# A change to a kernel

A Trainium2 kernel in Tile for eight cores. Each change is traced through the code before it is run; then its result is given, and at the end why.

## The inputs

From the reference program:

~~~python
D_MODEL = 1024
BATCH = 1
SEQ = 2048
DEPTH = 1
HEAD_DIM = D_MODEL // 16
ATTN_HEADS = 6
ATTN_WIDTH = ATTN_HEADS * HEAD_DIM
ATTN_PATTERNS = ((128, 1), (512, 4), (2048, 16))
HEADS_PER_PATTERN = ATTN_HEADS // len(ATTN_PATTERNS)
CONV_GROUPS = 4
CONV_WIDTH = CONV_GROUPS * HEAD_DIM
CONV_TAPS = 31
LRU_HEADS = 6
LRU_WIDTH = LRU_HEADS * HEAD_DIM
LRU_CONV_TAPS = 4
LRU_C = 8.0
MIX_WIDTH = ATTN_WIDTH + CONV_WIDTH + LRU_WIDTH
D_FF = 4 * D_MODEL
RMS_EPS = 1e-6
LN_EPS = 1e-5
Q0 = 0
K0 = Q0 + ATTN_WIDTH
V0 = K0 + ATTN_WIDTH
CA0 = V0 + ATTN_WIDTH
CG0 = CA0 + CONV_WIDTH
LG0 = CG0 + CONV_WIDTH
LX0 = LG0 + LRU_WIDTH
IN_COLS = LX0 + LRU_WIDTH
kernel_name = "hymba_style_conv_dilattn_rglru_block"
_drawn_inputs = setup_float32
def setup_float32(seed: int = 0) -> dict:
    key = jax.random.key(0)
    ks = jax.random.split(key, 20)
    n = jax.random.normal
    f32 = jnp.float32
    x = n(ks[0], (BATCH, SEQ, D_MODEL), f32)
    norm1_g = 1.0 + 0.02 * n(ks[1], (DEPTH, D_MODEL), f32)
    w_in = n(ks[2], (DEPTH, D_MODEL, IN_COLS), f32) * D_MODEL ** -0.5
    conv_dw_w = n(ks[3], (DEPTH, CONV_TAPS, CONV_WIDTH), f32) * CONV_TAPS ** -0.5
    conv_dw_b = 0.02 * n(ks[4], (DEPTH, CONV_WIDTH), f32)
    conv_ln_g = 1.0 + 0.02 * n(ks[5], (DEPTH, CONV_WIDTH), f32)
    conv_ln_b = 0.02 * n(ks[6], (DEPTH, CONV_WIDTH), f32)
    lru_conv_w = n(ks[7], (DEPTH, LRU_CONV_TAPS, LRU_WIDTH), f32) * LRU_CONV_TAPS ** -0.5
    lru_conv_b = 0.02 * n(ks[8], (DEPTH, LRU_WIDTH), f32)
    blk = LRU_WIDTH // LRU_HEADS
    lru_wa = n(ks[9], (DEPTH, LRU_HEADS, blk, blk), f32) * blk ** -0.5
    lru_ba = 0.02 * n(ks[10], (DEPTH, LRU_WIDTH), f32)
    lru_wx = n(ks[11], (DEPTH, LRU_HEADS, blk, blk), f32) * blk ** -0.5
    lru_bx = 0.02 * n(ks[12], (DEPTH, LRU_WIDTH), f32)
    a_c = jax.random.uniform(ks[13], (DEPTH, LRU_WIDTH), f32, 0.9, 0.999)
    a0 = a_c ** (1.0 / LRU_C)
    lru_lambda = jnp.log(a0) - jnp.log1p(-a0)
    w_out = n(ks[14], (DEPTH, MIX_WIDTH, D_MODEL), f32) * MIX_WIDTH ** -0.5
    norm2_g = 1.0 + 0.02 * n(ks[15], (DEPTH, D_MODEL), f32)
    w_up = n(ks[16], (DEPTH, D_MODEL, D_FF), f32) * D_MODEL ** -0.5
    w_down = n(ks[17], (DEPTH, D_FF, D_MODEL), f32) * D_FF ** -0.5
    final_g = 1.0 + 0.02 * n(ks[18], (D_MODEL,), f32)
    return {"x": x, "norm1_g": norm1_g, "w_in": w_in, "conv_dw_w": conv_dw_w, "conv_dw_b": conv_dw_b,
            "conv_ln_g": conv_ln_g, "conv_ln_b": conv_ln_b, "lru_conv_w": lru_conv_w, "lru_conv_b": lru_conv_b,
            "lru_wa": lru_wa, "lru_ba": lru_ba, "lru_wx": lru_wx, "lru_bx": lru_bx, "lru_lambda": lru_lambda,
            "w_out": w_out, "norm2_g": norm2_g, "w_up": w_up, "w_down": w_down, "final_g": final_g}
def setup_float32(seed=0):
    import zlib
    import numpy as np
    out = dict(_drawn_inputs(seed))
    spreads = {}
    factors = {'norm1_g': 5.126,
     'conv_dw_b': 31.836,
     'conv_ln_g': 59.464,
     'conv_ln_b': 64.0,
     'lru_ba': 21.866,
     'lru_bx': 43.41,
     'norm2_g': 10.456,
     'final_g': 25.334,
     'lru_conv_b': 5.156}
    for name, (base, spread) in spreads.items():
        noise = np.random.default_rng([zlib.crc32(name.encode()), seed]).standard_normal(out[name].shape)
        drawn = base * np.exp(spread * noise) if base else spread * noise
        out[name] = __import__('jax').numpy.asarray(drawn.astype(out[name].dtype))
    for name, factor in factors.items():
        out[name] = (out[name] * factor).astype(out[name].dtype)
    return out
def setup_inputs():
    return {k: jnp.asarray(v).astype(jnp.bfloat16) for k, v in setup_float32(0).items()}
~~~

## The kernel

This version passes the check below.

~~~python
import numpy as np
import ml_dtypes
import concourse.bass as bass
import concourse.tile as tile
from concourse import mybir
from concourse.dve_ops import TENSOR_TENSOR_REDUCE_ADD_MIN
from concourse.libnrt import PhysicalAddress, get_dma_mask_from_physical, logical_to_physical_core_id
from concourse.kernels.custom_comms.mesh import (
    tile_mesh_allgather_device,
    tile_mesh_alltoall_device,
)
BF = mybir.dt.bfloat16
F32 = mybir.dt.float32
ACT = mybir.ActivationFunctionType
ALU = mybir.AluOpType
AX = mybir.AxisListType
GROUPS = [list(range(8))]
BIG = 1.0e30
D = 1024
def input_shard_spec():
    return {}
def _tables():
    p = np.arange(128)
    ident = np.eye(128, dtype=np.float32)
    nat = (p % 16) * 8 + p // 16
    perm = np.zeros((128, 128), np.float32)
    perm[p, nat] = 1.0
    def neg(dist, ok):
        return np.where(ok, -dist, -BIG).astype(np.float32)
    kk = np.arange(256)
    d1 = nat[:, None] + 128 - kk[None, :]
    t1 = np.zeros((2, 128, 2, 256), np.float32)
    for later in range(2):
        for a in range(2):
            t1[later, :, a] = neg(d1, (d1 >= 0) & (d1 <= 128) & ((kk >= 128) | (later + a > 0)))
    base = lambda a: 256 * (p % 8) + 128 * a + 8 * (p // 8)
    own = 8 * np.arange(256)
    t3 = np.zeros((128, 2, 256), np.float32)
    t2 = np.zeros((2, 128, 2, 512), np.float32)
    for a in range(2):
        dt = base(a)[:, None] - own[None, :]
        t3[:, a] = neg(dt // 16, (dt >= 0) & (dt % 16 == 0))
        for half in range(2):
            shift = 4 if half == 0 else -4
            d = np.concatenate([dt, dt - shift], axis=1)
            t2[half, :, a] = neg(d // 4, (d >= 0) & (d <= 512))
    flags = np.zeros((8, 128, 10), np.float32)
    for c in range(8):
        flags[c, :, 0] = -BIG if c == 0 else 0.0
        flags[c, :, 1] = 0.0 if c == 0 else 1.0
        if c > 0:
            flags[c, :, 2 + c - 1] = 1.0
    slopes = 2.0 ** (-8.0 * np.arange(1, 7) / 6)
    s = [float(slopes[h] * (1, 4, 16)[h // 2]) for h in range(6)]
    qs = np.zeros((128, 3), np.float32)
    for h in range(6):
        qs[(h % 2) * 64 : (h % 2) * 64 + 64, h // 2] = 0.125 / s[h]
    return ident, perm, t1, t2, t3, flags, s, qs
def kernel(tc, ins, outs):
    nc = tc.nc
    out = outs[0]
    bf = lambda a: np.ascontiguousarray(a).astype(ml_dtypes.bfloat16)
    ident_n, perm_n, t1_n, t2_n, t3_n, flags_n, slope, qs_n = _tables()
    i_ident = nc.inline_tensor(bf(ident_n), "c_ident")
    packed = np.concatenate(
        [perm_n, t3_n.reshape(128, 512)], axis=1
    )
    i_pack = nc.inline_tensor(bf(packed), "c_pack")
    i_id32 = nc.inline_tensor(bf(np.tile(np.eye(32, dtype=np.float32), (4, 1))), "c_idsmall")
    i_t1 = nc.inline_tensor(bf(t1_n), "c_tone")
    i_t2 = nc.inline_tensor(bf(t2_n), "c_ttwo")
    flags_n = np.concatenate([flags_n, np.broadcast_to(qs_n, (8, 128, 3))], axis=2)
    i_flags = nc.inline_tensor(np.ascontiguousarray(flags_n), "c_flags")
    x = ins["x"][0]
    w_in = ins["w_in"][0].rearrange("(k p) c -> p k c", p=128)
    w_out = ins["w_out"][0].rearrange("(k p) c -> p k c", p=128)
    w_up = ins["w_up"][0].rearrange("(k p) f -> p k f", p=128)
    w_down = ins["w_down"][0].rearrange("(f p) d -> p f d", p=128)
    pid = nc.sync.partition_id()
    from contextlib import ExitStack
    es = ExitStack()
    with es:
        P = lambda name, bufs=1, **k: es.enter_context(tc.tile_pool(name=name, bufs=bufs, **k))
        cp = P("const")
        wp = P("weights", 6)
        keep = P("keep")
        sm_ = P("small", 4)
        mes = ExitStack()
        es.callback(mes.close)
        M = lambda name, bufs=1, **k: mes.enter_context(tc.tile_pool(name=name, bufs=bufs, **k))
        xp = M("xraw", 5)
        wk = M("work", 2)
        big = M("big")
        pp = P("psum", 1, space=bass.MemoryType.PSUM)
        BANKS = {"z": 4, "S": 2}
        def bank(dtype=F32, tag="z"):
            return pp.tile([128, 512 if dtype == F32 else 1024], dtype, name=f"bank_{tag}", tag=tag, bufs=BANKS[tag])
        turned = pp.tile([128, 2, 512], BF, name="turned")
        summed = pp.tile([128, 4, 128], F32, name="summed")
        ident = cp.tile([128, 128], BF, name="ident")
        rows1 = cp.tile([11, 128], BF, name="rows1")
        nc.scalar.dma_start(rows1[0:8, :], ins["norm1_g"][0].rearrange("(a b) -> a b", b=128))
        nc.scalar.dma_start(rows1[8:11, :], ins["lru_lambda"][0].rearrange("(a b) -> a b", b=128))
        nc.scalar.dma_start(ident[:], i_ident[:])
        rows2 = cp.tile([76, 128], BF, name="rows2")
        nc.gpsimd.memset(rows2[:], 0.0)
        nc.gpsimd.dma_start(rows2[0:62, :], ins["conv_dw_w"][0].rearrange("k (t b) -> (k t) b", b=128))
        nc.gpsimd.dma_start(rows2[64:76, :], ins["lru_conv_w"][0].rearrange("k (t b) -> (k t) b", b=128))
        id32 = cp.tile([128, 32], BF, name="id32")
        nc.gpsimd.dma_start(id32[:], i_id32[:])
        xs_view = x.rearrange("(a p r) d -> r a p d", a=2, r=8)
        xn_view = x.rearrange("(b p) d -> b p d", p=128)
        def load_x(kind, a, dst=None):
            t = dst if dst is not None else xp.tile([128, D], BF, name="xr")
            if kind == "own":
                nc.sync.dma_start(t[:], xs_view[bass.ds(pid, 1), a][0])
            elif kind == "oth":
                nc.sync.dma_start(t[:], xs_view[bass.ds((pid + 4) % 8, 1), a][0])
            else:
                nc.sync.dma_start(t[:], xn_view[bass.ds((pid * 2 + (15 + a)) % 16, 1)][0])
            return t
        x_keep = [keep.tile([128, D], BF, name=f"xk{a}") for a in range(2)]
        xr_nat = [load_x("nat", 0)]
        xr_nat += [load_x("nat", 1 + a, x_keep[a]) for a in range(2)]
        manual = ExitStack()
        es.callback(manual.close)
        E = mybir.EngineType
        manual.enter_context(tc.manual_schedule(engines={E.PE, E.Activation, E.DVE, E.Pool}))
        ones = cp.tile([128, 128], BF, name="ones")
        nc.vector.memset(ones[:], 1.0 / 256)
        minus = cp.tile([128, 128], BF, name="minus")
        nc.vector.memset(minus[:], -1.0 / 256)
        uc2 = big.tile([128, 2, 292], BF, name="uc2")
        lneps = cp.tile([128, 1], F32, name="lneps")
        nc.vector.memset(lneps[:], 1e-5)
        nhalf = cp.tile([128, 2], F32, name="nhalf")
        nc.vector.memset(nhalf[:], -0.5)
        wab = cp.tile([128, 2, 3, 128], BF, name="wab")
        nc.vector.memset(wab[:], 0.0)
        nc.vector.memset(uc2[:, :, 288:292], 0.0)
        centre = cp.tile([128, 128], BF, name="centre")
        nc.vector.tensor_tensor(centre[:], ident[:], ones[:], ALU.subtract)
        ps = bank(BF)
        nc.tensor.transpose(ps[:, 0:11], rows1[:], ident[0:11, 0:11])
        g1c = cp.tile([128, 11], F32, name="g1c")
        nc.vector.tensor_copy(g1c[:], ps[:, 0:11])
        der = cp.tile([128, 32], F32, name="der")
        hba, hbx, sp, nsp, hlg, hlb = (slice(0, 3), slice(3, 6), slice(6, 9), slice(9, 12), slice(12, 14), slice(14, 16))
        dc = lambda s, i: der[:, s.start + i : s.start + i + 1]
        lam = g1c[:, 8:11]
        tmpc = cp.tile([128, 16], F32, name="tmpc")
        nc.vector.tensor_scalar(tmpc[:, 0:3], lam, -1.0, 0.0, ALU.mult, ALU.max)
        nc.vector.tensor_scalar(tmpc[:, 3:6], lam, 1.0, 0.0, ALU.mult, ALU.max)
        nc.vector.tensor_tensor(tmpc[:, 6:9], tmpc[:, 0:3], tmpc[:, 3:6], ALU.add)
        nc.scalar.activation(tmpc[:, 6:9], tmpc[:, 6:9], ACT.Exp, scale=-1.0)
        ps = bank(BF)
        nc.tensor.transpose(ps[:, 0:76], rows2[:], ident[0:76, 0:76])
        hcw = cp.tile([128, 64], BF, name="hcw")
        nc.vector.tensor_scalar_mul(hcw[:], ps[:, 0:64], 0.5)
        rw = cp.tile([128, 12], BF, name="rw")
        nc.vector.tensor_copy(rw[:], ps[:, 64:76])
        ps = bank()
        for g in range(8):
            taps = hcw[:].rearrange("p (q s t) -> p t s q", q=8, s=4)[:, g // 4]
            for s_ in range(4):
                nc.tensor.matmul(
                    ps[s_ * 32 : s_ * 32 + 32, g * 8 : g * 8 + 8],
                    ident[:, (g % 4) * 32 : (g % 4) * 32 + 32],
                    taps[:, s_, :],
                    start=True,
                    stop=True,
                    tile_position=(0, s_ * 32),
                )
        wc4 = cp.tile([128, 64], BF, name="wc4")
        nc.vector.tensor_copy(wc4[:], ps[:, 0:64])
        dcw = big.tile([128, 64, 32], BF, name="dcw")
        drw = cp.tile([128, 12, 128], BF, name="drw")
        def conv_taps(i):
            sl = slice(i * 16, i * 16 + 16)
            nc.vector.tensor_tensor(
                dcw[:, sl, :],
                id32[:].unsqueeze(1).broadcast_to([128, 16, 32]),
                wc4[:, sl].unsqueeze(2).broadcast_to([128, 16, 32]),
                ALU.mult,
            )
        def lru_taps(i):
            sl = slice(i * 4, i * 4 + 4)
            nc.vector.tensor_tensor(
                drw[:, sl, :],
                ident[:].unsqueeze(1).broadcast_to([128, 4, 128]),
                rw[:, sl].unsqueeze(2).broadcast_to([128, 4, 128]),
                ALU.mult,
            )
        rows = [cp.tile([n, 128], BF, name=f"rows_{n}") for n in (9, 14)]
        cols = cp.tile([128, 24], F32, name="cols")
        col = {}
        starts = (0, 9)
        fold = lambda nm: ins[nm][0].rearrange("(a b) -> a b", b=128)
        params = [
            ("rb", 3, fold("lru_conv_b")),
            ("ba", 3, fold("lru_ba")),
            ("bx", 3, fold("lru_bx")),
            ("cb", 2, fold("conv_dw_b")),
            ("lg", 2, fold("conv_ln_g")),
            ("lb", 2, fold("conv_ln_b")),
            ("g2", 8, fold("norm2_g")),
        ]
        def load_rows(some, part):
            at = 0
            for nm, n, src in some:
                nc.gpsimd.dma_start(rows[part][at : at + n, :], src)
                col[nm] = starts[part] + at
                at += n
        def turn_rows(part):
            n = (9, 14)[part]
            ps = bank(BF)
            nc.tensor.transpose(ps[:, 0:n], rows[part][:], ident[0:n, 0:n])
            nc.vector.tensor_copy(cols[:, starts[part] : starts[part] + n], ps[:, 0:n])
        def halve(s_, nm):
            n = s_.stop - s_.start
            nc.vector.tensor_scalar_mul(der[:, s_], cols[:, col[nm] : col[nm] + n], 0.5)
        load_rows(params[:3], 0)
        C = lambda nm, i=0: cols[:, col[nm] + i : col[nm] + i + 1]
        w_qk = wp.tile([128, 8, 768], BF, name="w_qk", tag="w")
        w_vc = wp.tile([128, 8, 896], BF, name="w_vc", tag="w")
        w_lr = wp.tile([128, 8, 768], BF, name="w_lr", tag="w")
        nc.sync.dma_start(w_lr[:, :, 384:768], w_in[:, :, 2048:2432])
        flags = cp.tile([128, 13], F32, name="flags")
        nc.sync.dma_start(flags[:], i_flags[bass.ds(pid, 1)][0])
        qs = flags[:, 10:13]
        xr_own = [load_x("own", a) for a in range(2)]
        for g, nm in enumerate(("lru_wa", "lru_wx")):
            for e in range(2):
                o = e * 64
                nc.sync.dma_start(
                    wab[o : o + 64, g, :, o : o + 64], ins[nm][0].rearrange("(t e) i o -> e i t o", e=2)[e]
                )
        nc.sync.dma_start(w_qk[:, :, 0:384], w_in[:, :, 0:384])
        nc.sync.dma_start(w_qk[:, :, 384:768], w_in[:, :, 384:768])
        pack = cp.tile([128, 640], BF, name="pack")
        nc.sync.dma_start(pack[:], i_pack[:])
        perm = pack[:, 0:128]
        tb3 = pack[:, 128:640].rearrange("p (a k) -> p a k", a=2)
        nc.sync.dma_start(w_vc[:, :, 0:384], w_in[:, :, 768:1152])
        xr_oth = [load_x("oth", a) for a in range(2)]
        nc.sync.dma_start(w_vc[:, :, 384:896], w_in[:, :, 1152:1664])
        tb2 = cp.tile([128, 2, 512], BF, name="tb2")
        nc.sync.dma_start(tb2[:], i_t2[bass.ds(pid // 4, 1)][0])
        tb1 = cp.tile([128, 2, 256], BF, name="tb1")
        nc.sync.dma_start(tb1[:], i_t1[bass.ds((pid + 7) // 8, 1)][0])
        nc.sync.dma_start(w_lr[:, :, 0:384], w_in[:, :, 1664:2048])
        w_o = wp.tile([128, 8, D], BF, name="w_o", tag="w")
        nc.sync.dma_start(w_o[:], w_out)
        w_u = []
        for j in range(4):
            t = wp.tile([128, 8, 1024], BF, name=f"w_u{j}", tag="w")
            nc.sync.dma_start(t[:], w_up[:, :, j * 1024 : (j + 1) * 1024])
            w_u.append(t)
        gf = cp.tile([128, D], BF, name="gf")
        nc.sync.dma_start(gf[:], ins["final_g"][:].partition_broadcast(128))
        xT = big.tile([128, 8, 896], BF, name="xT")
        def rstd_of(ssq, eps=1e-6):
            v = sm_.tile([128, 1], F32, name="msq")
            r = sm_.tile([128, 1], F32, name="rstd")
            nc.gpsimd.tensor_scalar(v[:], ssq, 1.0 / D, eps, ALU.mult, ALU.add)
            nc.gpsimd.tensor_tensor(r[:], v[:], nhalf[:, 0:1], ALU.pow)
            return r
        def norm_of(xr):
            junk = wk.tile([128, D], BF, name="junk", bufs=1)
            ssq = sm_.tile([128, 1], F32, name="ssq")
            nc.scalar.activation(junk[:], xr[:], ACT.Square, accum_out=ssq[:])
            return xr, rstd_of(ssq[:])
        def scaled(xr, r):
            xn = wk.tile([128, D], BF, name="xn", bufs=4)
            nc.vector.tensor_scalar_mul(xn[:], xr[:], r[:])
            return xn
        def flip(xn):
            ps = bank(BF)
            for k in range(8):
                nc.tensor.transpose(ps[:, k * 128 : (k + 1) * 128], xn[:, k * 128 : (k + 1) * 128], ident[:])
            return ps
        def settle(ps, c0):
            nc.vector.tensor_tensor(
                xT[:, :, c0 : c0 + 128],
                ps[:].rearrange("p (k t) -> p k t", k=8),
                g1c[:, 0:8].unsqueeze(2).broadcast_to([128, 8, 128]),
                ALU.mult,
            )
        def zT(w, c0, x0, n):
            ps = bank()
            for k in range(8):
                nc.tensor.matmul(ps[:, 0:n], w[:, k, c0 : c0 + 128], xT[:, k, x0 : x0 + n], start=k == 0, stop=k == 7)
            return ps
        def ztok(w, c0, n, x0):
            ps = bank()
            for k in range(8):
                nc.tensor.matmul(ps[:, 0:n], xT[:, k, x0 : x0 + 128], w[:, k, c0 : c0 + n], start=k == 0, stop=k == 7)
            return ps
        qT = [big.tile([128, 256], BF, name=f"qT{g}") for g in range(3)]
        kT = [big.tile([128, n], BF, name=f"kT{g}") for g, n in ((0, 384), (1, 512), (2, 256))]
        v_own = [big.tile([128, 256], BF, name=f"vo{a}") for a in range(2)]
        v_oth = [big.tile([128, 128], BF, name=f"vx{a}") for a in range(2)]
        v_nat = [big.tile([128, 128], BF, name=f"vn{a}") for a in range(3)]
        def make_q(g):
            ps = zT(w_qk, g * 128, 0 if g else 640, 256)
            if g:
                o_, i_ = qT[g][:].rearrange("p (a m s) -> p s a m", a=2, s=8), ps[:, 0:256].rearrange("p (s a m) -> p s a m", s=8, a=2)
            else:
                o_, i_ = qT[0][:].rearrange("p (a r m) -> p a m r", a=2, r=8), ps[:, 0:256].rearrange("p (a m r) -> p a m r", a=2, r=8)
            nc.scalar.activation(o_, i_, ACT.Identity, scale=qs[:, g : g + 1])
        def make_k(g, x0, n, o=0):
            ps = zT(w_qk, 384 + g * 128, x0, n)
            nc.scalar.copy(kT[g][:, o : o + n], ps[:, 0:n])
        def make_v(dst, c0, n, x0):
            ps = ztok(w_vc, c0, n, x0)
            nc.scalar.copy(dst[:], ps[:, 0:n])
        Y1 = big.tile([128, 2, 68], F32, name="Y1")
        Y23 = big.tile([128, 2, 2, 68], F32, name="Y23")
        Yr = big.tile([128, 2, 2, 68], F32, name="Yr")
        class Unit:
            n_out = 0
            def __init__(self, g, a, h, keys, vals, tb, Y):
                self.n = len(U)
                self.g, self.a, self.h, self.keys, self.vals, self.tb, self.Y = g, a, h, keys, vals, tb, Y
                self.W, self.lo = len(vals) * 128, h * 64
            def scores(self):
                g, W, h, lo, Y = self.g, self.W, self.h, self.lo, self.Y
                S = bank(tag="S")
                nc.tensor.matmul(
                    S[:, 0:W],
                    qT[g][lo : lo + 64, self.a * 128 : (self.a + 1) * 128],
                    kT[g][lo : lo + 64, self.keys : self.keys + W],
                    start=True,
                    stop=True,
                )
                nc.vector.custom_op(
                    TENSOR_TENSOR_REDUCE_ADD_MIN,
                    out=S[:, 0:W],
                    in0=S[:, 0:W],
                    in1=self.tb,
                    s0=3.0e38,
                    s1=-slope[2 * g + h],
                    accum_out=Y[:, 66 + h : 67 + h],
                )
                self.pr = wk.tile([128, 512], BF, name="pr", bufs=3)
                nc.scalar.activation(
                    self.pr[:, 0:W],
                    S[:, 0:W],
                    ACT.Exp,
                    scale=-1.0,
                    bias=Y[:, 66 + h : 67 + h],
                    accum_out=Y[:, 64 + h : 65 + h],
                )
            def turn(self):
                pt = turned[:, self.n % 2, :]
                for b in range(self.W // 128):
                    nc.tensor.transpose(pt[:, b * 128 : (b + 1) * 128], self.pr[:, b * 128 : (b + 1) * 128], ident[:])
                self.pT = wk.tile([128, 512], BF, name="pT", bufs=3)
                nc.vector.tensor_copy(self.pT[:, 0 : self.W], pt[:, 0 : self.W])
            def values(self):
                if self.h == 0:
                    Unit.n_out += 1
                O, lo, vals = summed[:, Unit.n_out % 4, :], self.lo, self.vals
                for b, v in enumerate(vals):
                    nc.tensor.matmul(
                        O[:, lo : lo + 64],
                        self.pT[:, b * 128 : (b + 1) * 128],
                        v[:, lo : lo + 64],
                        start=b == 0,
                        stop=b == len(vals) - 1,
                    )
                if self.h == 1:
                    nc.scalar.copy(self.Y[:, 0:64].bitcast(BF), O[:, 0:128])
        U = []
        for a in range(2):
            for h in range(2):
                U.append(Unit(2, a, h, 0, [v_own[0][:, 128:256], v_own[1][:, 128:256]], tb3[:, a, :], Y23[:, a, 1, :]))
        for a in range(2):
            for h in range(2):
                vals = [v_own[0][:, 0:128], v_own[1][:, 0:128], v_oth[0][:], v_oth[1][:]]
                U.append(Unit(1, a, h, 0, vals, tb2[:, a, :], Y23[:, a, 0, :]))
        for a in range(2):
            for h in range(2):
                U.append(Unit(0, a, h, a * 128, [v_nat[a][:], v_nat[a + 1][:]], tb1[:, a, :], Y1[:, a, :]))
        def step(i):
            if i >= 3:
                U[i - 3].values()
            if 2 <= i <= len(U) + 1:
                U[i - 2].turn()
            if i < len(U):
                U[i].scores()
        mixT = keep.tile([128, 8, 256], BF, name="mixT")
        xr = big.tile([128, 3, 260], BF, name="xrl")
        u = big.tile([128, 3, 256], BF, name="ul")
        av = big.tile([128, 3, 256], F32, name="av")
        bv = big.tile([128, 3, 256], F32, name="bv")
        gg = big.tile([128, 3, 256], BF, name="gg")
        carry = big.tile([128, 6], F32, name="carry")
        every = big.tile([128, 8, 6], F32, name="every")
        sumr = big.tile([128, 3], F32, name="sumr")
        q2 = big.tile([128, 3, 256], F32, name="q2")
        hh = q2
        wv = big.tile([128, 3, 256], BF, name="wv")
        def lru_in(t):
            ps = zT(w_lr, 384 + t * 128, 636, 260)
            nc.scalar.copy(xr[:, t, :], ps[:, 0:260])
            nc.vector.tensor_scalar(xr[:, t, 0:4], xr[:, t, 0:4], flags[:, 1:2], None, ALU.mult)
        def lru_conv(t):
            ps = bank()
            for k in range(4):
                nc.tensor.matmul(ps[:, 0:256], drw[:, k * 3 + t, :], xr[:, t, 1 + k : 257 + k], start=k == 0, stop=k == 3)
            nc.scalar.activation(u[:, t, :], ps[:, 0:256], ACT.Identity, bias=C("rb", t))
        def lru_gates(t):
            ps = bank()
            for g in range(2):
                nc.tensor.matmul(ps[:, g * 256 : (g + 1) * 256], wab[:, g, t, :], u[:, t, :], start=True, stop=True)
            th = wk.tile([128, 2, 256], F32, name="th")
            nc.scalar.activation(th[:, 0, :], ps[:, 0:256], ACT.Tanh, scale=0.5, bias=dc(hba, t), accum_out=sumr[:, t : t + 1])
            nc.scalar.activation(av[:, t, :], th[:, 0, :], ACT.Exp, scale=dc(nsp, t), bias=dc(nsp, t))
            ty = wk.tile([128, 256], F32, name="ty", tag="f1", bufs=4)
            nc.scalar.activation(ty[:], th[:, 0, :], ACT.Tanh, scale=dc(sp, t), bias=dc(sp, t))
            nc.scalar.activation(th[:, 1, :], ps[:, 256:512], ACT.Tanh, scale=0.5, bias=dc(hbx, t))
            a2 = wk.tile([128, 256], F32, name="a2", tag="f1", bufs=4)
            nc.scalar.activation(a2[:], av[:, t, :], ACT.Square)
            nc.vector.scalar_tensor_tensor(q2[:, t, :], a2[:], 1.0, ty[:], ALU.add, ALU.mult)
            nc.vector.scalar_tensor_tensor(wv[:, t, :], th[:, 1, :], 1.0, u[:, t, :], ALU.add, ALU.mult)
        ge, gz = {}, {}
        def gate_in(t):
            ps = gz[t] = zT(w_lr, t * 128, 640, 256)
            ge[t] = wk.tile([128, 256], F32, name="ge", bufs=3)
            nc.scalar.activation(ge[t][:], ps[:, 0:256], ACT.Square)
            nc.vector.tensor_scalar(ge[t][:], ge[t][:], 0.044715, 1.0, ALU.mult, ALU.add)
            nc.vector.tensor_tensor(ge[t][:], ge[t][:], ps[:, 0:256], ALU.mult)
            nc.scalar.activation(ge[t][:], ge[t][:], ACT.Tanh, scale=0.7978845608028654)
        def gate_out(t):
            nc.vector.scalar_tensor_tensor(gg[:, t, :], ge[t][:], 1.0, gz[t][:, 0:256], ALU.add, ALU.mult)
        ucv = big.tile([128, 2, 256], BF, name="ucv")
        usq = big.tile([128, 2, 256], BF, name="usq")
        u4 = big.tile([128, 4, 2, 288], BF, name="u4")
        def glu(t):
            pg = zT(w_vc, 640 + t * 128, 608, 288)
            th = wk.tile([128, 288], F32, name="thc", bufs=1)
            nc.scalar.activation(th[:], pg[:, 0:288], ACT.Tanh, scale=0.5)
            pa = zT(w_vc, 384 + t * 128, 608, 288)
            nc.vector.scalar_tensor_tensor(uc2[:, t, 0:288], th[:], 1.0, pa[:, 0:288], ALU.add, ALU.mult)
            nc.vector.tensor_scalar(uc2[:, t, 0:32], uc2[:, t, 0:32], flags[:, 1:2], None, ALU.mult)
        def lru_local(t):
            nc.vector.tensor_tensor(bv[:, t, :], q2[:, t, :], wv[:, t, :], ALU.mult)
            nc.vector.tensor_tensor_scan(hh[:, t, :], av[:, t, :], bv[:, t, :], 0.0, ALU.mult, ALU.add)
            nc.vector.tensor_copy(carry[:, 3 + t : 4 + t], hh[:, t, 255:256])
        def spread(t):
            for g in range(4):
                ps = bank()
                for s_ in range(4):
                    nc.tensor.matmul(
                        ps[s_ * 32 : s_ * 32 + 32, 0:288],
                        ident[:, g * 32 : g * 32 + 32],
                        uc2[:, t, s_ : 288 + s_],
                        start=True,
                        stop=True,
                        tile_position=(0, s_ * 32),
                    )
                if g % 2:
                    nc.scalar.copy(u4[:, g, t, :], ps[:, 0:288])
                else:
                    nc.vector.tensor_copy(u4[:, g, t, :], ps[:, 0:288])
        def depthwise(t):
            ps = bank()
            for q in range(8):
                for g in range(4):
                    nc.tensor.matmul(
                        ps[g * 32 : g * 32 + 32, 0:256],
                        dcw[:, (t * 4 + g) * 8 + q, :],
                        u4[:, g, t, 2 + 4 * q : 258 + 4 * q],
                        start=q == 0,
                        stop=q == 7,
                        tile_position=(0, g * 32),
                    )
            nc.scalar.activation(ucv[:, t, :], ps[:, 0:256], ACT.Identity, bias=C("cb", t))
        HALVES = [(a, h) for a in range(2) for h in range(2)]
        def project(part, acc, halves=HALVES):
            for a, h in halves:
                if (a, h) not in acc:
                    acc[a, h] = bank(tag="SSzz"[a * 2 + h])
                for k in part:
                    nc.tensor.matmul(
                        acc[a, h][:],
                        mixT[:, k, a * 128 : (a + 1) * 128],
                        w_o[:, k, h * 512 : (h + 1) * 512],
                        start=k == 3,
                        stop=k == 2,
                    )
        def weigh():
            nm = big.tile([128, 2, 3, 2], F32, name="nm")
            lw = big.tile([128, 2, 3, 2], F32, name="lw")
            nc.vector.tensor_copy(nm[:, :, 0, :], Y1[:, :, 66:68])
            nc.vector.tensor_copy(lw[:, :, 0, :], Y1[:, :, 64:66])
            nc.vector.tensor_copy(nm[:, :, 1:3, :], Yr[:, :, :, 66:68])
            nc.vector.tensor_copy(lw[:, :, 1:3, :], Yr[:, :, :, 64:66])
            mn = big.tile([128, 2, 2], F32, name="mn")
            nc.vector.tensor_reduce(mn[:], nm[:].rearrange("p a g h -> p a h g"), axis=AX.X, op=ALU.min)
            nc.vector.tensor_tensor(nm[:], mn[:].unsqueeze(2).broadcast_to([128, 2, 3, 2]), nm[:], ALU.subtract)
            nc.scalar.activation(nm[:], nm[:], ACT.Exp)
            return nm, mn, lw
        def gather_heads(nm, mn, lw):
            nc.vector.tensor_tensor(lw[:], lw[:], nm[:], ALU.mult)
            nc.vector.reduce_sum(mn[:], lw[:].rearrange("p a g h -> p a h g"), axis=AX.X)
            nc.vector.reciprocal(mn[:], mn[:])
            nc.vector.tensor_tensor(nm[:], nm[:], mn[:].unsqueeze(2).broadcast_to([128, 2, 3, 2]), ALU.mult)
            ya = big.tile([128, 2, 3, 128], BF, name="ya")
            for a in range(2):
                for g in range(3):
                    src = (Y1[:, a, 0:64] if g == 0 else Yr[:, a, g - 1, 0:64]).bitcast(BF)
                    nc.vector.tensor_tensor(
                        ya[:, a, g, :].rearrange("p (h d) -> p h d", h=2),
                        src.rearrange("p (h d) -> p h d", h=2),
                        nm[:, a, g, :].unsqueeze(2).broadcast_to([128, 2, 64]),
                        ALU.mult,
                    )
                ps = bank(BF)
                for g in range(3):
                    nc.tensor.transpose(ps[:, g * 128 : (g + 1) * 128], ya[:, a, g, :], perm)
                nc.scalar.copy(mixT[:, 0:3, a * 128 : (a + 1) * 128], ps[:, 0:384].rearrange("p (g t) -> p g t", g=3))
        nn = [norm_of(t) for t in xr_nat]
        nc.scalar.activation(tmpc[:, 9:12], tmpc[:, 6:9], ACT.Ln, bias=1.0)
        nc.scalar.activation(tmpc[:, 12:15], tmpc[:, 9:12], ACT.Exp)
        no = [norm_of(t) for t in xr_own]
        load_rows(params[3:], 1)
        fl = [flip(scaled(*nn[0])), flip(scaled(*nn[1]))]
        settle(fl[0], 512)
        fl.append(flip(scaled(*nn[2])))
        settle(fl[1], 640)
        settle(fl[2], 768)
        lru_taps(0)
        fl = [flip(scaled(*n)) for n in no]
        lru_taps(1)
        lru_taps(2)
        nc.vector.tensor_tensor(tmpc[:, 0:3], tmpc[:, 0:3], tmpc[:, 9:12], ALU.add)
        nc.vector.tensor_scalar_mul(der[:, sp], tmpc[:, 0:3], 4.0)
        nc.vector.tensor_scalar_mul(der[:, nsp], tmpc[:, 0:3], -4.0)
        lru_in(0)
        for a in range(2):
            settle(fl[a], a * 128)
        conv_taps(0)
        conv_taps(1)
        conv_taps(2)
        conv_taps(3)
        manual.close()
        manual.enter_context(tc.manual_schedule(engines={E.Pool}))
        lru_in(1)
        lru_in(2)
        turn_rows(0)
        halve(hba, "ba")
        halve(hbx, "bx")
        for t in range(3):
            lru_conv(t)
        make_q(2)
        lru_gates(0)
        make_k(2, 0, 256)
        lru_gates(1)
        make_q(1)
        lru_gates(2)
        make_k(1, 0, 256)
        sm = sm_.tile([128, 3], F32, name="sm")
        nc.vector.tensor_scalar(sm[:], sumr[:], 256.0, None, ALU.add)
        nc.vector.tensor_tensor(sm[:], sm[:], der[:, nsp], ALU.mult)
        nc.scalar.activation(carry[:, 0:3], sm[:], ACT.Exp)
        nc.scalar.activation(q2[:], q2[:], ACT.Sqrt, scale=0.25)
        no = [norm_of(t) for t in xr_oth]
        make_v(v_own[0], 128, 256, 0)
        make_v(v_own[1], 128, 256, 128)
        step(0)
        lru_local(0)
        glu(0)
        turn_rows(1)
        g2b = cols[:, col["g2"] : col["g2"] + 8]
        halve(hlg, "lg")
        halve(hlb, "lb")
        step(1)
        lru_local(1)
        xn = [scaled(*n) for n in no]
        glu(1)
        step(2)
        lru_local(2)
        tile_mesh_allgather_device(tc, every[:], carry[:], "R p f -> S p R f", replica_groups=GROUPS, stream="lru")
        fl = [flip(t) for t in xn]
        step(3)
        for a in range(2):
            settle(fl[a], 256 + a * 128)
        spread(0)
        make_k(1, 256, 256, 256)
        spread(1)
        step(4)
        make_v(v_oth[0], 128, 128, 256)
        make_v(v_oth[1], 128, 128, 384)
        depthwise(0)
        step(5)
        make_q(0)
        depthwise(1)
        step(6)
        make_k(0, 512, 384)
        ce = [bank() for t in range(2)]
        for t in range(2):
            for s_ in range(2):
                nc.tensor.matmul(ce[t][:, 0:256], (centre if s_ == t else minus)[:], ucv[:, s_, :], start=s_ == 0, stop=s_ == 1)
        for t in range(2):
            nc.scalar.activation(usq[:, t, :], ce[t][:, 0:256], ACT.Square)
        step(7)
        psq = bank()
        for t in range(2):
            nc.tensor.matmul(psq[:, 0:256], ones[:], usq[:, t, :], start=t == 0, stop=t == 1)
        var = wk.tile([128, 256], F32, name="var", tag="f1", bufs=4)
        nc.scalar.activation(var[:], psq[:, 0:256], ACT.Sqrt, bias=lneps[:])
        step(8)
        rs = wk.tile([128, 256], F32, name="rs", tag="f1", bufs=4)
        nc.vector.reciprocal(rs[:], var[:])
        e, th = [], []
        for t in range(2):
            e.append(wk.tile([128, 256], F32, name="lne", tag="f1", bufs=4))
            nc.vector.tensor_tensor(e[t][:], ce[t][:, 0:256], rs[:], ALU.mult)
            th.append(wk.tile([128, 256], F32, name="thl", tag="f1", bufs=4))
            nc.scalar.activation(th[t][:], e[t][:], ACT.Tanh, scale=dc(hlg, t), bias=dc(hlb, t))
        for a in range(3):
            make_v(v_nat[a], 0, 128, 512 + a * 128)
        step(9)
        for t in range(2):
            nc.vector.tensor_scalar(e[t][:], e[t][:], dc(hlg, t), dc(hlb, t), ALU.mult, ALU.add)
            nc.vector.scalar_tensor_tensor(mixT[:, 3 + t, :], th[t][:], 1.0, e[t][:], ALU.add, ALU.mult)
        step(10)
        tile_mesh_alltoall_device(
            tc,
            Yr[:].rearrange("p a g f -> p (a g f)"),
            Y23[:].rearrange("p a g f -> p (a g f)"),
            "R (m S) f -> S (R m) f",
            replica_groups=GROUPS,
        )
        gate_in(0)
        step(11)
        gate_in(1)
        step(12)
        gate_out(0)
        gate_in(2)
        hs = big.tile([128, 8], F32, name="hs")
        hin = big.tile([128, 3], F32, name="hin")
        def resume(t):
            nc.vector.tensor_tensor_scan(hs[:], every[:, :, t], every[:, :, 3 + t], 0.0, ALU.mult, ALU.add)
            sel = sm_.tile([128, 8], F32, name="sel")
            nc.vector.tensor_tensor(sel[:], hs[:], flags[:, 2:10], ALU.mult)
            nc.vector.reduce_sum(hin[:, t : t + 1], sel[:], axis=AX.X)
            nc.vector.tensor_tensor_scan(hh[:, t, :], av[:, t, :], bv[:, t, :], hin[:, t : t + 1], ALU.mult, ALU.add)
            nc.vector.scalar_tensor_tensor(mixT[:, 5 + t, :], hh[:, t, :], 0.5, gg[:, t, :], ALU.mult, ALU.mult)
        gate_out(1)
        step(13)
        resume(0)
        gate_out(2)
        step(14)
        resume(1)
        nm, mn, lw = weigh()
        resume(2)
        acc = {}
        project((3, 4), acc)
        project((5, 6, 7), acc)
        gather_heads(nm, mn, lw)
        w_d = []
        for j in range(4):
            t = wp.tile([128, 8, D], BF, name=f"w_d{j}", tag="w")
            nc.sync.dma_start(t[:], w_down[:, j * 8 : (j + 1) * 8, :])
            w_d.append(t)
        mes.close()
        fp = P("ffn", reuse_waits="tile")
        f2p = P("ffn2", 2, reuse_waits="tile")
        x2 = [fp.tile([128, D], F32, name=f"x2{a}") for a in range(2)]
        x2T = fp.tile([128, 8, 256], BF, name="x2T")
        rsq = fp.tile([128, 2], F32, name="rsq")
        xb = {}
        def residual(a, h):
            sl = slice(h * 512, (h + 1) * 512)
            nc.vector.tensor_tensor(x2[a][:, sl], acc[a, h][:], x_keep[a][:, sl], ALU.add)
            xb[a, h] = f2p.tile([128, 512], BF, name="xb")
            nc.scalar.copy(xb[a, h][:], x2[a][:, sl])
        def refold(a, h):
            pt = bank(BF)
            for k in range(4):
                nc.tensor.transpose(pt[:, k * 128 : (k + 1) * 128], xb[a, h][:, k * 128 : (k + 1) * 128], ident[:])
            nc.vector.tensor_tensor(
                x2T[:, h * 4 : h * 4 + 4, a * 128 : (a + 1) * 128],
                pt[:, 0:512].rearrange("p (k t) -> p k t", k=4),
                g2b[:, h * 4 : h * 4 + 4].unsqueeze(2).broadcast_to([128, 4, 128]),
                ALU.mult,
            )
        prev = None
        for a in range(2):
            for h in range(2):
                project((0, 1, 2), acc, [(a, h)])
                residual(a, h)
                if prev:
                    refold(*prev)
                prev = (a, h)
        refold(*prev)
        for a in range(2):
            junk = f2p.tile([128, D], BF, name="junk")
            ssq = sm_.tile([128, 1], F32, name="ssq")
            nc.scalar.activation(junk[:], x2[a][:], ACT.Square, accum_out=ssq[:])
            nc.vector.tensor_scalar(ssq[:], ssq[:], 1.0 / D, 1e-6, ALU.mult, ALU.add)
            nc.vector.reciprocal(rsq[:, a : a + 1], ssq[:])
        manual.close()
        ffT = fp.tile([128, 32, 256], BF, name="ffT")
        for f2 in range(16):
            ps = bank(tag="z")
            for s_ in range(2):
                f = f2 * 2 + s_
                for k in range(8):
                    nc.tensor.matmul(
                        ps[:, s_ * 256 : (s_ + 1) * 256],
                        w_u[f // 8][:, k, (f % 8) * 128 : (f % 8 + 1) * 128],
                        x2T[:, k, :],
                        start=k == 0,
                        stop=k == 7,
                    )
            rl = f2p.tile([128, 512], BF, name="rl")
            nc.scalar.activation(rl[:], ps[:], ACT.Relu)
            nc.vector.tensor_tensor(ffT[:, f2 * 2 : f2 * 2 + 2, :].rearrange("p f t -> p (f t)"), rl[:], rl[:], ALU.mult)
        outv = out[0].rearrange("(r a p) d -> a p r d", a=2, p=128)
        def down(a, h, f, po):
            nc.tensor.matmul(
                po[:],
                ffT[:, f, a * 128 : (a + 1) * 128],
                w_d[f // 8][:, f % 8, h * 512 : (h + 1) * 512],
                start=f == 0,
                stop=f == 31,
            )
        def rank0(arm):
            base = arm.logical - arm.logical % 8
            return PhysicalAddress.from_phys(logical_to_physical_core_id(base))
        def arrivals(arm, ranks):
            base = arm.logical - arm.logical % 8
            return sum(
                get_dma_mask_from_physical(logical_to_physical_core_id(base + k), int(arm) % 128).bit_count()
                for k in ranks
            )
        def push(cc, arm, dst, src, sem):
            to = rank0(arm)
            cc.remote_dma(
                dst,
                src,
                remote_sem=sem,
                pid=to.pnc,
                routing_id=to.rid,
                dma_engine_mask=get_dma_mask_from_physical(int(arm) % 128, to.phys),
            )
        NEAR, FAR = range(1, 4), range(4, 8)
        rec = fp.tile([128, 8, D], BF, name="rec")
        W = D // 2 + 1
        recn = fp.tile([128, 4, W], F32, name="recn")
        recf = fp.tile([128, 4, W], F32, name="recf")
        slot = lambda k: (recn if k < 4 else recf)[:, k % 4, :]
        for t in (rec, recn, recf):
            nc.gpsimd.memset(t[:], 0.0)
        warm = fp.tile([128, 1], F32, name="warm")
        nc.scalar.activation(warm[:], lneps[:], ACT.Sqrt)
        po = [bank() for _ in range(2)]
        for f in range(32):
            for h in range(2):
                down(0, h, f, po[h])
        ss = sm_.tile([128, 2], F32, name="ss2")
        junk = f2p.tile([128, D], BF, name="junk")
        for h in range(2):
            sl = slice(h * 512, (h + 1) * 512)
            nc.vector.scalar_tensor_tensor(x2[0][:, sl], po[h][:], rsq[:, 0:1], x2[0][:, sl], ALU.mult, ALU.add)
            nc.scalar.activation(junk[:, sl], x2[0][:, sl], ACT.Square, accum_out=ss[:, h : h + 1])
        ssq = sm_.tile([128, 1], F32, name="ssq")
        nc.vector.tensor_tensor(ssq[:], ss[:, 0:1], ss[:, 1:2], ALU.add)
        r = rstd_of(ssq[:])
        yo = fp.tile([128, D], BF, name="yo")
        nc.vector.scalar_tensor_tensor(yo[:], x2[0][:], r[:], gf[:], ALU.mult, ALU.mult)
        with tc.collective(replica_groups=GROUPS, shared_outs=[rec[:]], sems=1, stream="first") as cc:
            for arm in tc.SwitchCoreId([E.Pool], n=128):
                rank = arm.logical % 8
                if rank:
                    push(cc, arm, rec[:, rank, :], yo[:], cc.sems[0])
                else:
                    cc.wait_entry_barrier(synchronizes=[rec[:]])
                    cc.wait_inc(cc.sems[0], arrivals(arm, range(1, 8)), acquire=[rec[:]])
        nc.sync.dma_start(outv[0][:, 0:1, :], yo[:].unsqueeze(1))
        nc.sync.dma_start(outv[0][:, 1:8, :], rec[:, 1:8, :])
        ss = fp.tile([128, 3], F32, name="ss3")
        xl = fp.tile([128, W], F32, name="xl")
        xlb = xl[:, 0 : W - 1].bitcast(BF)
        pre = fp.tile([128, 1], F32, name="pre")
        rt = fp.tile([128, 1], F32, name="rt")
        junk = f2p.tile([128, D], BF, name="junk")
        cuts = (0, 512, 768, 1024)
        for i in range(3):
            sl = slice(cuts[i], cuts[i + 1])
            n = cuts[i + 1] - cuts[i]
            po = bank(tag="z" if i == 1 else "S")
            for f in range(32):
                nc.tensor.matmul(
                    po[:, 0:n],
                    ffT[:, f, 128:256],
                    w_d[f // 8][:, f % 8, sl],
                    start=f == 0,
                    stop=f == 31,
                )
            nc.vector.scalar_tensor_tensor(x2[1][:, sl], po[:, 0:n], rsq[:, 1:2], x2[1][:, sl], ALU.mult, ALU.add)
            nc.scalar.activation(junk[:, sl], x2[1][:, sl], ACT.Square, accum_out=ss[:, i : i + 1])
            nc.vector.tensor_tensor(xlb[:, sl], x2[1][:, sl], gf[:, sl], ALU.mult)
            if i == 1:
                nc.vector.tensor_tensor(pre[:], ss[:, 0:1], ss[:, 1:2], ALU.add)
                nc.vector.tensor_scalar(pre[:], pre[:], 1.0 / D, 1e-6, ALU.mult, ALU.add)
        nc.scalar.activation(rt[:], ss[:, 2:3], ACT.Sqrt, scale=1.0 / D, bias=pre[:])
        nc.vector.reciprocal(xl[:, W - 1 : W], rt[:])
        with tc.collective(replica_groups=GROUPS, shared_outs=[recn[:], recf[:]], sems=3, stream="last") as cc:
            early, near, far = cc.sems
            for arm in tc.SwitchCoreId([E.Pool], n=128):
                rank = arm.logical % 8
                if rank:
                    for i in range(3):
                        sl = slice(cuts[i] // 2, cuts[i + 1] // 2 if i < 2 else W)
                        push(cc, arm, slot(rank)[:, sl], xl[:, sl], early if i < 2 else near if rank in NEAR else far)
                else:
                    cc.wait_entry_barrier(synchronizes=[recn[:], recf[:]])
                    cc.wait_inc(early, 2 * arrivals(arm, range(1, 8)), acquire=[recn[:], recf[:]])
                    cc.wait_inc(near, arrivals(arm, NEAR), acquire=[recn[:]])
                    cc.wait_inc(far, arrivals(arm, FAR), acquire=[recf[:]])
        yl = fp.tile([128, 8, D], BF, name="yl")
        for k in range(8):
            src = slot(k) if k else xl[:]
            nc.vector.tensor_scalar_mul(yl[:, k, :], src[:, 0 : W - 1].bitcast(BF), src[:, W - 1 : W])
            (nc.scalar if k % 2 else nc.sync).dma_start(outv[1][:, k : k + 1, :], yl[:, k : k + 1, :])
~~~

## The check

Each version is built for the chip and then run in the instruction-level simulator with its race detector on. The run must end, and the outputs must be finite and agree with the reference within bounds. A version can fail by a data race, a semaphore race, a deadlock, NaN or inf, wrong values, a read of memory that it has not written, or a refusal by the build. The simulator fills memory that was never written with NaN and refuses most reads of bytes that still belong to an earlier tile. Tile gives a tile its slot at its first write; tiles of one tag take their slots in the order in which the code first writes them, while other ready work may be reordered; a deadlock over slots is found when the kernel is built.

## Change 1, to the kernel above

~~~diff
--- before.py
+++ after.py
@@ -262,8 +262,8 @@
         def rstd_of(ssq, eps=1e-6):
             v = sm_.tile([128, 1], F32, name="msq")
             r = sm_.tile([128, 1], F32, name="rstd")
-            nc.gpsimd.tensor_scalar(v[:], ssq, 1.0 / D, eps, ALU.mult, ALU.add)
-            nc.gpsimd.tensor_tensor(r[:], v[:], nhalf[:, 0:1], ALU.pow)
+            nc.vector.tensor_scalar(v[:], ssq, 1.0 / D, eps, ALU.mult, ALU.add)
+            nc.vector.tensor_scalar(r[:], v[:], -0.5, None, ALU.pow)
             return r
         def norm_of(xr):
             junk = wk.tile([128, D], BF, name="junk", bufs=1)
~~~

### Trace

1. The diff has one hunk, in `rstd_of`. The `1/D, eps` step writing `v` (tag `msq`) moves from GpSimd to VectorE. The power step writing `r` (tag `rstd`) moves too, and becomes a `tensor_scalar` with immediate -0.5 instead of a `tensor_tensor` reading `nhalf[:, 0:1]`. Tiles involved are `msq`, `rstd` and `ssq` from `sm_ = P("small", 4)`, four slots per tag, each [128, 1] fp32. No PSUM, hand-written semaphore or shape changes.

2. Operands. `v`, `ssq` and `r` are fp32 in SBUF, and VectorE reads and writes SBUF. Each new instruction has one tensor input, so the two-input quadrant case of the Trainium skill (VectorE) does not apply. The form with `None` before a single op already occurs in `nc.vector.tensor_scalar(xr[:, t, 0:4], ..., None, ALU.mult)`. Whether VectorE has `pow` is something the Trainium skill does not say; no printed line rules it out.

3. Values. v = ssq/1024 + eps, then v to the power -0.5: the same formula. `nhalf` held -0.5, so the immediate agrees; `nhalf` is still set but no longer read here. Is `v` read by the power step before it has landed? The skill's VectorE page warns that the pipeline drain does not make a same-engine read-after-write safe; Tile tracks that dependency on `v` and emits the wait. No fault in values or ordering there.

4. Call sites. `norm_of` is called for `xr_nat` (3 tiles), then `xr_own` (2), then `xr_oth` (2). `rstd_of(ssq[:])` is called once more near the end. Engine order matters: `manual.enter_context(tc.manual_schedule(engines={E.PE, E.Activation, E.DVE, E.Pool}))` opens before these calls, and `manual.close()` comes only after `conv_taps(3)`. It is then re-entered with Pool alone. So the first five calls fall in the stretch where VectorE is named as manually scheduled, which by its name keeps the code's order.

5. Slots for `rstd`, in code order. `nn = [norm_of(t) for t in xr_nat]` writes r0, r1, r2 into slots 0, 1, 2. `no = [norm_of(t) for t in xr_own]` writes r3 into slot 3, and r4 needs a fifth slot, so it must take slot 0 back from r0.

6. Who releases r0? Its reader is `nc.vector.tensor_scalar_mul(xn[:], xr[:], r[:])`, reached through `fl = [flip(scaled(*nn[0])), flip(scaled(*nn[1]))]`. That line stands after `no = ...` and after `load_rows(params[3:], 1)`. The reader is on VectorE.

7. Before the change, r4's write stood on Pool. Pool could stall for slot 0 while VectorE, whose queue held nothing of `rstd_of`, went on to `scaled(*nn[0])`, freeing r0. Pool then continued to the `load_rows` DMAs. No cycle.

8. After the change the VectorE order is: v0, r0, v1, r1, v2, r2, v3, r3, v4, r4, then `scaled(*nn[0])`. r4's write waits for the release of r0. That release waits for `scaled(*nn[0])`, which stands behind r4 on the same ordered engine. Neither can go first: a cycle.

9. Do the other tags add or loosen anything? `msq`: v4 needs v0's slot, and v0's last reader is the r0 write, earlier on VectorE, so it is free. `ssq`: the fifth ssq, written by the ScalarE Square, needs ssq0, read by the v0 step, also earlier. `junk` has one buffer but only ScalarE uses it. Thus only `rstd` closes the ring, with 5 live tiles against 4 slots.

10. Could reordering save it? Outside manual mode the scheduler could issue `scaled(*nn[0])` ahead of r4, since it does not depend on r4 and is no first write of an `rstd` tile. With `E.DVE` in the manual set that freedom is absent. The later `xr_oth` calls run with VectorE automatic, and their predecessors have all been read by code above, so they add no ring. The final call is alone.

11. Weighing. The values and races close. The slot cycle follows from the printed order and count, does not depend on timing, and is met when Tile allocates slots, before simulation. A remaining doubt is the exact meaning of `manual_schedule`, taken from its name, and the legality of `pow`. The forecast is a deadlock over the `rstd` slots, found at build.

Verdict before the run: it deadlocks (chance of passing: 8 in 100).

### Result

The version deadlocked.

~~~text
concourse.bass_interp.DeadlockException: Deadlock detected!
Tile rstd_320 (needed by I-322, InstTensorScalarPtr from kernel.py::266) is waiting for a slot of tag 'rstd' (without tag= or offset=, a tile's tag is its name) of pool 'small' (bufs=4); all of that tag's slots are held by rstd_290, rstd_297, rstd_304, rstd_313.
Tile w_u2_249 (needed by I-250, InstDMACopy from kernel.py::257) is waiting for a slot of tag 'w' of pool 'weights' (bufs=6); all of that tag's slots are held by w_lr_216, w_o_243, w_qk_214, w_u0_245, w_u1_247, w_vc_215.
If the tiles on a line above must be live at the same time, raise bufs= for their tag or give some of them another tag.
Core 0, ins I-252, InstDMACopy from kernel.py::257 deadlocked waiting for instruction I-250, InstDMACopy from kernel.py::257 to start in instruction I-252
Core 0, ins I-328, InstTensorScalarPtr from kernel.py::275 deadlocked waiting for instruction I-322, InstTensorScalarPtr from kernel.py::266 to start in instruction I-328
Core 0, ins I-330, InstMatmult from kernel.py::280 deadlocked waiting for instruction I-328, InstTensorScalarPtr from kernel.py::275 to complete in instruction I-330
Core 0, ins I-331, InstMatmult from kernel.py::280 deadlocked waiting for instruction I-328, InstTensorScalarPtr from kernel.py::275 to complete in instruction I-331
Core 0, ins I-331, InstMatmult from kernel.py::280 deadlocked waiting for instruction I-330, InstMatmult from kernel.py::280 to start in instruction I-331
Core 0, ins I-332, InstMatmult from kernel.py::280 deadlocked waiting for instruction I-331, InstMatmult from kernel.py::280 to start in instruction I-332
Core 0, ins I-333, InstMatmult from kernel.py::280 deadlocked waiting for instruction I-331, In
~~~

## Trying a fix

Step 8 found this fault, with step 9's count of five against four. I-322 at line 266 is the fifth rstd write; the held rstd_290, 297, 304 and 313 are the first four, and I-328 at line 275 is `scaled(*nn[0])`, stuck behind it. A fifth rstd slot is needed.

~~~diff
--- before.py
+++ after.py
@@ -261,6 +261,6 @@
         xT = big.tile([128, 8, 896], BF, name="xT")
         def rstd_of(ssq, eps=1e-6):
-            v = sm_.tile([128, 1], F32, name="msq")
-            r = sm_.tile([128, 1], F32, name="rstd")
+            v = sm_.tile([128, 1], F32, name="msq", bufs=3)
+            r = sm_.tile([128, 1], F32, name="rstd", bufs=5)
             nc.vector.tensor_scalar(v[:], ssq, 1.0 / D, eps, ALU.mult, ALU.add)
             nc.vector.tensor_scalar(r[:], v[:], -0.5, None, ALU.pow)
~~~

Five `rstd` slots hold all five scales, so the fifth write need not wait for `scaled(*nn[0])`. SBUF is nearly full by count, so `msq` gives up one slot and the total stays the same. Three `msq` slots suffice: each is freed by the power step right behind it on VectorE. The later `xr_oth` scales reuse slots whose readers stand earlier. The remaining risk is the value or simulation of `pow` on VectorE. Chance of passing: 92 in 100.

The patched version stopped with an error in the simulator.

~~~text
concourse.bass_interp.WorkerFailure: Worker process crashed during simulation: 1 (exit code 1), 2 (exit code 1), 4 (exit code 1), 5 (exit code 1), 6 (exit code 1), 7 (exit code 1), 8 (exit code 1)
Worker 1 raised NotImplementedError: DVE TensorScalarPtr wait:S[DVE_88]>=15 out=[dt.float32@rstd_290_set:[[1, 128], [1, 1]]] in=[dt.float32@msq_289_set:[[1, 128], [1, 1]], -0.5] op0=AluOpType.pow reverse0=False op1=AluOpType.bypass reverse1=False apply_transpose=False is_tensor_scalar_addr=False is_scalar_tensor_tensor=False is_tensor_tensor_scan=False negate_second_output=False  update:S[DVE_88]++1 layer=timed_kernel: pow has no VectorE implementation on trn2 (neuron-cc rejects it); use GpSimd
(The other workers' errors are in this exception's `raised`, and on stderr.)
~~~

### A second try, on top of the first

The first try closed the slot deadlock, which had hidden a second fault: the build now passes and simulation starts. The message says `pow` has no VectorE implementation on trn2 and names GpSimd. Its instruction writes `rstd_290` from `msq_289` with the immediate -0.5, the first power step. That is the second line of the change, so the trace's step 2 left open what decides here. The same slip occurs at no other printed place: `rstd_of` holds the only `pow`, and all eight calls run through it. The repair must put that line back on GpSimd, where the passing version ran it as a `tensor_tensor` against `nhalf`, which is still set. The scale-and-eps step stays on VectorE. A reciprocal with a ScalarE Sqrt would also do, but would add ScalarE work to the fixed order.

~~~diff
--- before.py
+++ after.py
@@ -264,5 +264,5 @@
             r = sm_.tile([128, 1], F32, name="rstd", bufs=5)
             nc.vector.tensor_scalar(v[:], ssq, 1.0 / D, eps, ALU.mult, ALU.add)
-            nc.vector.tensor_scalar(r[:], v[:], -0.5, None, ALU.pow)
+            nc.gpsimd.tensor_tensor(r[:], v[:], nhalf[:, 0:1], ALU.pow)
             return r
         def norm_of(xr):
~~~

The power step is again the form that passed. New is the handover from VectorE to Pool on `msq`, which Tile orders. With three `msq` slots, the fourth write waits for the first power step and the fifth for the second. Those wait only for earlier VectorE writes, and five `rstd` slots let Pool write all five without waiting for `scaled`. So no ring forms, and the slot total equals the original. A late surprise in the simulator remains the small risk. Chance of passing: 95 in 100.

The patched version passed the check.

The runs confirm that five `rstd` slots end the deadlock and that the power step belongs on Pool; nothing was run on a chip. The patch cures both faults and gives up the power step's move to VectorE. With that step on Pool, four slots per tag would do by the code's order. The `bufs` edits were not run apart in that state, so neither is proven needed, and `bufs=3` makes the fourth `msq` write wait for Pool.

## Why change 1 failed

Two rules decide this. A tile whose tag has no free slot waits for the last access of one of the holders to free one; where the last accesses of all the holders stand later on the same engine under `manual_schedule(engines={..., E.DVE, ...})`, the wait can never end. The first comes from how Tile gives slots, the second from the order that the manual schedule keeps. Before the change the power step stood on Pool, so VectorE could go on to the read in `scaled` while Pool waited.

The slot deadlock hid a second fault. `ALU.pow` has no VectorE implementation on trn2, and the simulator's message says that neuron-cc rejects it; GpSimd runs it. The first try's version was built, then stopped in the simulator at the first such step. The passing kernel kept the only `pow` on `nc.gpsimd`, which protected it from both faults.

The `w_u2` line is a consequence: its load is the seventh tile of a tag with six slots, and the matmuls that would free one stand behind the stop. The first try left that tag as it was, and the version was then built.

On a chip. The build stops while the instructions are being ordered, so no program exists and nothing reaches a chip.

The trace in hindsight. The forecast was right, and steps 5 to 8 decided it. Step 9's account of `msq` and `ssq` holds. Step 10 rested on the meaning of `manual_schedule`, taken from its name; the result bears out that VectorE kept code order there. Step 2 left the `pow` question open and step 11 kept it as a doubt. The first try settled it: with the deadlock gone, the simulator refused `pow` on VectorE, so the change had a second fault whatever the slot count. The trace did not foresee the stalled `w` tag.

To carry over. When a tile's write moves to another engine that is under manual scheduling, count the tiles of its tag written in code order before the first freeing read on that engine, and compare with `bufs`. Check too that the new engine has the operation: a deadlock found at build hides that fault.
